# A change to a kernel

A Trainium2 kernel in raw Bass. Each change is traced through the code before it is run; then its result is given, and at the end why.

## The inputs

From the reference program:

~~~python
D_MODEL = 1024
BATCH = 1
SEQ = 512
DEPTH = 2
CHUNK = 64
N_META = 16
SSM_GROUP = 16
SSM_GROUPS = D_MODEL // SSM_GROUP
SSM_STATE = 64
SSM_DT_MIN = 1e-3
SSM_DT_MAX = 1e-1
N_HEADS = 16
N_KV_HEADS = 4
HEAD_DIM = 64
Q_PER_KV = N_HEADS // N_KV_HEADS
WINDOW = 128
WINDOW_CHUNKS = WINDOW // CHUNK
QKV_DIM = (N_HEADS + 2 * N_KV_HEADS) * HEAD_DIM
D_FF = -(-8 * D_MODEL // (3 * 256)) * 256
RMS_EPS = 1e-5
NEG_INF = -1e30
kernel_name = "interleaved_s5_swa_sink_hybrid"
_drawn_inputs = setup_inputs
def setup_inputs(seed: int = 0) -> dict:
    key = jax.random.key(seed)
    ks = jax.random.split(key, 24)
    n_ssm = (DEPTH + 1) // 2
    n_att = DEPTH // 2
    f32 = jnp.float32
    nrm = lambda k, shape, s: jax.random.normal(k, shape, f32) * s
    n_idx = jnp.arange(SSM_STATE, dtype=f32)
    return {
        "x": nrm(ks[0], (BATCH, SEQ, D_MODEL), 1.0),
        "meta_tokens": nrm(ks[1], (N_META, D_MODEL), 1.0),
        "ln_mix": 1.0 + nrm(ks[2], (DEPTH, D_MODEL), 0.02),
        "ln_ffn": 1.0 + nrm(ks[3], (DEPTH, D_MODEL), 0.02),
        "ssm_lam_re": -0.5 + nrm(ks[4], (n_ssm, SSM_GROUPS, SSM_STATE), 0.01),
        "ssm_lam_im": math.pi * n_idx[None, None, :] + nrm(ks[5], (n_ssm, SSM_GROUPS, SSM_STATE), 0.01),
        "ssm_log_dt": jax.random.uniform(ks[6], (n_ssm, SSM_GROUPS), f32,
                                         minval=math.log(SSM_DT_MIN), maxval=math.log(SSM_DT_MAX)),
        "ssm_b_re": nrm(ks[7], (n_ssm, SSM_GROUPS, SSM_STATE, SSM_GROUP), (2 * SSM_GROUP) ** -0.5),
        "ssm_b_im": nrm(ks[8], (n_ssm, SSM_GROUPS, SSM_STATE, SSM_GROUP), (2 * SSM_GROUP) ** -0.5),
        "ssm_c_re": nrm(ks[9], (n_ssm, SSM_GROUPS, SSM_GROUP, SSM_STATE), SSM_STATE ** -0.5),
        "ssm_c_im": nrm(ks[10], (n_ssm, SSM_GROUPS, SSM_GROUP, SSM_STATE), SSM_STATE ** -0.5),
        "ssm_d": nrm(ks[11], (n_ssm, D_MODEL), 1.0),
        "ssm_w_glu_a": nrm(ks[12], (n_ssm, D_MODEL, D_MODEL), D_MODEL ** -0.5),
        "ssm_w_glu_b": nrm(ks[13], (n_ssm, D_MODEL, D_MODEL), D_MODEL ** -0.5),
        "attn_w_qkv": nrm(ks[14], (n_att, D_MODEL, QKV_DIM), D_MODEL ** -0.5),
        "attn_b_qkv": nrm(ks[15], (n_att, QKV_DIM), 0.02),
        "attn_sinks": nrm(ks[16], (n_att, N_HEADS), 0.5),
        "attn_w_o": nrm(ks[17], (n_att, N_HEADS * HEAD_DIM, D_MODEL), (N_HEADS * HEAD_DIM) ** -0.5),
        "attn_b_o": nrm(ks[18], (n_att, D_MODEL), 0.02),
        "ffn_w_gate": nrm(ks[19], (DEPTH, D_MODEL, D_FF), D_MODEL ** -0.5),
        "ffn_w_up": nrm(ks[20], (DEPTH, D_MODEL, D_FF), D_MODEL ** -0.5),
        "ffn_w_down": nrm(ks[21], (DEPTH, D_FF, D_MODEL), D_FF ** -0.5),
        "ln_f": 1.0 + nrm(ks[22], (D_MODEL,), 0.02),
    }
def setup_inputs(seed=0):
    import zlib
    import numpy as np
    out = dict(_drawn_inputs(seed))
    spreads = {}
    factors = {'ln_mix': 5.061,
     'ln_ffn': 2.93,
     'ssm_lam_re': 64.0,
     'attn_b_qkv': 2.863,
     'attn_sinks': 64.0,
     'attn_b_o': 19.821,
     'ln_f': 7.964}
    for name, (base, spread) in spreads.items():
        noise = np.random.default_rng([zlib.crc32(name.encode()), seed]).standard_normal(out[name].shape)
        drawn = base * np.exp(spread * noise) if base else spread * noise
        out[name] = __import__('jax').numpy.asarray(drawn.astype(out[name].dtype))
    for name, factor in factors.items():
        out[name] = (out[name] * factor).astype(out[name].dtype)
    return out
~~~

## The kernel

This version passes the check below. Parts that the changes do not touch are left out, as marked.

~~~python
import math
from contextlib import ExitStack
import concourse.bass as bass
from concourse import mybir
F32 = mybir.dt.float32
F32R = mybir.dt.float32r
ALU = mybir.AluOpType
ACT = mybir.ActivationFunctionType
AX_X = mybir.AxisListType.X
P = 128
D = 1024
KB = D // P
SEQ, META = 512, 16
L = SEQ + META
HALF = L // 2
EPS = 1e-5
GROUPS, GROUP, STATE = 64, 16, 64
T = P // GROUP
C = L // T
CS = C - 1
PAIRS = GROUPS // 2
BATCHES = 8
TA = 8
PB = PAIRS // BATCHES
GB = 2 * PB
LOG2E = 1.0 / math.log(2.0)
ROUND = 1.5 * 2.0 ** 23
TWO_PI_HIGH = 6.28125
TWO_PI_LOW = 2 * math.pi - TWO_PI_HIGH
PI_BELOW = 3.1415925
LAM_NAMES = ("lam_bar_re", "lam_bar_im", "w_re", "w_im", "decay", "turn_re", "turn_im")
HEADS, KV_HEADS, HD = 16, 4, 64
CHUNK = 64
QB = 2 * CHUNK
BLOCKS = SEQ // QB
BAND = 2 * CHUNK
WIN = META + BAND
WINDOWS = SEQ // CHUNK - 1
HALVES = ((0, 0), (0, 1), (1, 0), (1, 1))
ROWS = 32
STEPS = KV_HEADS * BLOCKS
GLU_EARLY = 6
FIRST_QUERIES = 3
QUERY_STEPS = 2 * (KB - FIRST_QUERIES)
WO_STEPS = {QUERY_STEPS + i: (i % 2, 2 * (i // 2)) for i in range(STEPS - QUERY_STEPS)}
WO_EARLY = 2 * (len(WO_STEPS) // 2)
SCALE = 1.0 / math.sqrt(HD)
FF = -(-8 * D // (3 * 256)) * 256
FB = FF // P
DOWN_TILES = ((0, 6), (6, 6), (12, 5), (17, 5))
QUAD_GLU, N_GLU = 0, 4
QUAD_UP = (4, 28)
N_UP = FB // 2
QUAD_DOWN = (QUAD_UP[0] + N_UP, QUAD_UP[1] + N_UP)
N_DOWN = 4
QUAD_KV = QUAD_DOWN[0] + 2 * N_DOWN
QUAD_Q = QUAD_KV + 1
QUAD_WO = QUAD_Q + 2
assert QUAD_WO + 2 == QUAD_UP[1]
VEC = {"ln_ffn0": 0, "ln_mix1": 8, "ln_ffn1": 16, "ln_f": 24, "b_o": 32, "b_qkv": 40}
VECS = 52
STREAM_LINE, STREAM_SHIFT = 512, 256
FIRST = 256
def trunk(nc, x, meta_tokens, ln_mix, ln_ffn, lam_re, lam_im, log_dt, b_re, b_im, c_re, c_im,
          ssm_d, w_glu_a, w_glu_b, w_qkv, b_qkv, sinks, w_o, b_o, w_gate, w_up, w_down, ln_f, out):
    ctx = ExitStack()
    with ctx:
        def sb(name, shape, dt=F32, scope=ctx, align=32):
            return scope.enter_context(nc.sbuf_tensor(name, shape, dt, align_bytes=align))
        def streamed(name, shape, scope=ctx):
            sb(name + "_shift", [P, STREAM_SHIFT // 4], scope=scope, align=STREAM_LINE)
            return sb(name, shape, F32R, scope=scope)
        def sem(name):
            return ctx.enter_context(nc.semaphore(name))
# ... lines 75 to 82 left out
        ident = sb("ident", [P, P])
# ... lines 84 to 91 left out
        banks = ctx.enter_context(nc.psum_tensor("banks", [P, 8, 512], F32))
        y_dram = nc.dram_tensor("y_dram", (BATCHES, T, GROUP, GB, C), F32, kind="Internal").ap()
        k_dram = nc.dram_tensor("k_dram", (BATCHES, PB, 2, GROUP, 2 * T - 1, GROUP), F32, kind="Internal").ap()
# ... lines 95 to 105 left out
        table_t = sb("table_t", [P, 2, PAIRS, TA // 2], scope=early)
# ... lines 107 to 119 left out
        s5 = ExitStack()
        loaded = ExitStack()
        braw = {k: sb("raw_" + k, [PAIRS, 2 * STATE * GROUP], scope=loaded) for k in ("b_re", "b_im", "c_re", "c_im")}
        loaded.close()
        inj = sb("inj", [P, 2, PB, T, GROUP], scope=s5)
        inj_t = sb("inj_t", [P, PB, T, GROUP], scope=s5)
        inj_T = sb("inj_T", [P, PB, 2, P], scope=s5)
        read = sb("read", [P, 3, 2, PB, T + 1, GROUP], scope=s5)
        read_t = sb("read_t", [P, PB, T, GROUP], scope=s5)
        k_lag = sb("k_lag", [P, 2, T, GROUP], scope=s5)
        k_toep = sb("k_toep", [P, 2, GB, P], scope=s5)
        turn = sb("turn", [P, 2, 2, PB, CS], scope=s5)
        turn_t = sb("turn_t", [P, 2, PB, TA, TA], scope=s5)
        decay_row = sb("decay_row", [P, PB, CS], scope=s5)
        rows_only = ExitStack()
        u_row = sb("u_row", [C, 2, 16, T, GROUP], scope=rows_only)
        rows_only.close()
        z = sb("z", [P, 2, PB, CS], scope=s5)
        zt = sb("zt", [P, 2, PB, CS], scope=s5)
        zs = sb("zs", [P, 2, PB, CS], scope=s5)
        state = sb("state", [P, 2, PB, CS], scope=s5)
        y_act = sb("y_act", [P, 2, GB, C], scope=s5)
        y_feat = sb("y_feat", [P, 2, T, C], scope=s5)
        u_state = sb("u_state", [P, GROUPS, C], scope=s5)
        nat = {k: sb("nat_" + k, [P, PAIRS, GROUP], scope=s5) for k in ("b_re", "b_im", "c_re", "neg_c_im")}
        bbar_pair = sb("bbar_pair", [P, 2, PAIRS, 2 * GROUP], scope=s5)
        lam_t = sb("lam_t", [P, len(LAM_NAMES), PAIRS], scope=s5)
        powr = sb("powr", [P, 2, T + 1, PAIRS], scope=s5)
        fine = sb("fine", [P, 2, PAIRS, TA + 1], scope=s5)
        coarse = sb("coarse", [P, 2, PAIRS, TA + 1], scope=s5)
# ... lines 150 to 205 left out
        nat_tr, nat_copied, nat_ready = sem("nat_tr"), sem("nat_copied"), sem("nat_ready")
        x_squared, mean_ready0, rstd0 = sem("x_squared"), sem("mean_ready0"), sem("rstd0")
        res_t, res_copied, u_normed, u_tr, u_copied = sem("res_t"), sem("res_copied"), sem("u_normed"), sem("u_tr"), sem("u_copied")
        inj_ready, inj_tr, inj_copied = sem("inj_ready"), sem("inj_tr"), sem("inj_copied")
        turn_ready, read_ready = sem("turn_ready"), sem("read_ready")
        v_ready, v_taken, k_ready, k_copied, zeros_made = sem("v_ready"), sem("v_taken"), sem("k_ready"), sem("k_copied"), sem("zeros_made")
        d_ready, state_ready, y_ready, gelu_ready, y_placed, y_stored, bbar_placed = sem("d_ready"), sem("state_ready"), sem("y_ready"), sem("gelu_ready"), sem("y_placed"), sem("y_stored"), sem("bbar_placed")
        gt_rounded, gt_split, pairs_cleared = sem("gt_rounded"), sem("gt_split"), sem("pairs_cleared")
        fine_ready, powers_ready, k_stored, zeros_stored = sem("fine_ready"), sem("powers_ready"), sem("k_stored"), sem("zeros_stored")
# ... lines 215 to 217 left out
        o_ready, o_rounded, o_split = sem("o_ready"), sem("o_rounded"), sem("o_split")
        scaled_ready, out_tr, out_left, out_right = sem("scaled_ready"), sem("out_tr"), sem("out_left"), sem("out_right")
        block = ctx.enter_context(nc.Block())
        def parts_of(n):
            return [(0, FIRST, 512 - FIRST), (FIRST, L - FIRST, 0)] if n == L else [(META, SEQ, 0)]
        def bank_view(first, n):
            if n != L:
                return banks[:, first, 0:SEQ]
            return banks[:, first:first + 2, :].rearrange("p b c -> p (b c)")[:, 512 - FIRST:512 - FIRST + L]
        def tokens_of(ap, n):
            return ap if n == L else ap[:, META:L]
        def layer_rows(full, short, m, n):
            return rows(full, m, 0, L) if n == L else rows(short, m, 0, SEQ)
        def cols(ap, n):
            return ap.rearrange("p (h c) -> p h c", h=2) if n == L else ap[:, META:L]
        def norm_tiles(n):
            return (88, 6, 0) if n == L else (128, 4, META)
        def rows(ap, m, a=0, e=L):
            return ap[:, m, a:e] if isinstance(m, int) else ap[:, bass.ds(m, 1), a:e].rearrange("p o c -> p (o c)")
        def gain_of(name, m):
            return vecs[:, VEC[name] + m:VEC[name] + m + 1] if isinstance(m, int) else vecs[:, bass.ds(m + VEC[name], 1)]
        def rstd_banks(n):
            return banks[:, 6:8, 0:HALF] if n == L else banks[:, 7, :]
        def scores_of(s):
            b0 = 2 + 2 * (s % 2)
            return banks[:, b0:b0 + 2, 0:2 * WIN].rearrange("p h (c k) -> p h c k", c=2)
        def meta_of(s):
            b0 = 2 + 2 * (s % 2)
            return banks[0:2 * ROWS, b0:b0 + 2, 2 * WIN:2 * WIN + P]
        def heads_out(o, s):
            kv, b = s // BLOCKS, s % BLOCKS
            return o[:, 2 * kv:2 * kv + 2, b * QB:(b + 1) * QB].rearrange("p j (c q) -> p c j q", c=2)
        @block.sync
        def _(sp):
            def load_tile(quad, tile, src, rows=KB, wait=True):
                if wait:
                    sp.wait_ge(w_split, 4 * quad + 2 * tile - 2)
                sp.dma_start(raw[:, tile, 0:rows, :], src).then_inc(raw_loaded[tile], 16)
            def by_rows(w):
                return w.rearrange("(k p) n -> p k n", p=P)
# ... lines 258 to 308 left out
            def load_ffn(layer):
                with sp.Fori(0, N_UP, 1) as i:
                    load_tile(QUAD_UP[layer] + i, 0, by_rows(w_gate[layer])[:, :, bass.ds(i * (2 * P), 2 * P)])
                    load_tile(QUAD_UP[layer] + i, 1, by_rows(w_up[layer])[:, :, bass.ds(i * (2 * P), 2 * P)])
                with sp.Fori(0, N_DOWN, 1) as i:
                    for t, (k0, nk) in enumerate(DOWN_TILES):
                        load_tile(QUAD_DOWN[layer] + 2 * i + t // 2, t % 2,
                                  by_rows(w_down[layer])[:, k0:k0 + nk, bass.ds(i * (2 * P), 2 * P)], rows=nk)
# ... lines 317 to 336 left out
        def _(pool):
            steps = [0]
            def step(ins):
                ins.then_inc(pool_step, 1)
                steps[0] += 1
                pool.wait_ge(pool_step, steps[0])
# ... lines 343 to 355 left out
            def cmul(dr, di, ar, ai, br, bi, t0, t1):
                nc.gpsimd.tensor_tensor(dr, ar, br, ALU.mult)
                nc.gpsimd.tensor_tensor(t0, ai, bi, ALU.mult)
                nc.gpsimd.tensor_tensor(di, ar, bi, ALU.mult)
                step(nc.gpsimd.tensor_tensor(t1, ai, br, ALU.mult))
                nc.gpsimd.tensor_tensor(dr, dr, t0, ALU.subtract)
                step(nc.gpsimd.tensor_tensor(di, di, t1, ALU.add))
            def turns(b):
                pr = slice(b * PB, (b + 1) * PB)
                if b >= 2:
                    pool.wait_ge(state_ready, b - 1)
                if b >= 1:
                    pool.wait_ge(turn_ready, b)
                shape = [P, PB, TA, TA]
                fr, fi = (fine[:, i, pr, 0:TA].unsqueeze(2).to_broadcast(shape) for i in range(2))
                gr, gi = (coarse[:, i, pr, 0:TA].unsqueeze(3).to_broadcast(shape) for i in range(2))
                tr, ti = (turn[:, b % 2, i, :, 0:TA * TA].rearrange("p r (a f) -> p r a f", f=TA) for i in range(2))
                nc.gpsimd.tensor_tensor(tr, gr, fr, ALU.mult)
                nc.gpsimd.tensor_tensor(turn_t[:, 0], gi, fi, ALU.mult)
                nc.gpsimd.tensor_tensor(ti, gr, fi, ALU.mult)
                step(nc.gpsimd.tensor_tensor(turn_t[:, 1], gi, fr, ALU.mult))
                nc.gpsimd.tensor_copy(turn[:, b % 2, 0, :, TA * TA], coarse[:, 0, pr, TA])
                nc.gpsimd.tensor_copy(turn[:, b % 2, 1, :, TA * TA], coarse[:, 1, pr, TA])
                nc.gpsimd.tensor_tensor(tr, tr, turn_t[:, 0], ALU.subtract)
                nc.gpsimd.tensor_tensor(ti, ti, turn_t[:, 1], ALU.add).then_inc(turn_ready, 1)
            def reads(b):
                pr = slice(b * PB, (b + 1) * PB)
                if b >= 3:
                    pool.wait_ge(y_ready, b - 2)
                rr, ri = read[:, b % 3, 0], read[:, b % 3, 1]
                cr = nat["c_re"][:, pr, :].unsqueeze(2)
                ci = nat["neg_c_im"][:, pr, :].unsqueeze(2)
                shape = [P, PB, T, GROUP]
                lr = powr[:, 0, 1:T + 1, pr].rearrange("p t r -> p r t").unsqueeze(3).to_broadcast(shape)
                li = powr[:, 1, 1:T + 1, pr].rearrange("p t r -> p r t").unsqueeze(3).to_broadcast(shape)
                crb, cib = cr.to_broadcast(shape), ci.to_broadcast(shape)
                nc.gpsimd.tensor_copy(rr[:, :, 0, :], nat["c_re"][:, pr, :])
                nc.gpsimd.tensor_copy(ri[:, :, 0, :], nat["neg_c_im"][:, pr, :])
                nc.gpsimd.tensor_tensor(rr[:, :, 1:, :], crb, lr, ALU.mult)
                step(nc.gpsimd.tensor_tensor(read_t[:], cib, li, ALU.mult))
                nc.gpsimd.tensor_tensor(rr[:, :, 1:, :], rr[:, :, 1:, :], read_t[:], ALU.add)
                step(nc.gpsimd.tensor_tensor(ri[:, :, 1:, :], cib, lr, ALU.mult))
                step(nc.gpsimd.tensor_tensor(read_t[:], crb, li, ALU.mult))
                nc.gpsimd.tensor_tensor(ri[:, :, 1:, :], ri[:, :, 1:, :], read_t[:], ALU.subtract).then_inc(read_ready, 1)
            pool.wait_ge(nat_copied, 4)
            nc.gpsimd.memset(k_toep[:, 0], 0.0).then_inc(zeros_made, 1)
            pool.wait_ge(powers_ready, 1)
            reads(0)
# ... lines 404 to 412 left out
                         tab[:, 0, :, k:k + 1].to_broadcast(shape), tab[:, 1, :, k:k + 1].to_broadcast(shape),
                         table_t[:, 0, :, 0:k], table_t[:, 1, :, 0:k])
                    k *= 2
            pool.wait_ge(nat_ready, 1)
            turns(0)
            for b in range(1, BATCHES):
                turns(b)
                reads(b)
            def norm(index, n):
                tt, nt, _ = norm_tiles(n)
                pool.wait_ge(mean_taken, index + 1)
                nc.gpsimd.tensor_tensor(rstd[0:tt, 0:nt], mean_sq[0:tt, 0:nt], neg_half[0:tt, 0:nt],
                                        ALU.pow).then_inc(rstd_ready, 1)
            def feed_forward(layer, n, it0):
                a, e = (0, L) if n == L else (META, L)
                with pool.Fori(0, N_UP, 1) as i:
                    for j in range(2):
                        pool.wait_ge(gate_ready, 2 * i + (2 * it0 + j + 1))
                        nc.gpsimd.tensor_tensor(gate[:, j, a:e], gate[:, j, a:e], rstd_row[:, a:e], ALU.mult).then_inc(gate_scaled, 1)
# ... lines 432 to 440 left out
        def _(act):
            def round_weights(quad, off, wait=True):
                quad, off = quad + off // 4, off % 4
                slot, j = off // 2, off % 2
                act.wait_ge(raw_loaded[slot], 16 * (quad + 1))
                if wait:
                    act.wait_ge(w_used, 4 * quad + off - 1)
                nc.scalar.copy(w_high[:, j], raw[:, slot, :, j * P:(j + 1) * P]).then_inc(w_rounded, 1)
# ... lines 449 to 486 left out
            act.wait_ge(vecs_t, 1)
            nc.scalar.copy(vecs[:], banks[:, 4, 0:VECS]).then_inc(vecs_ready, 1)
            act.wait_ge(vecs_ready, 1)
            nc.scalar.mul(q_bias[:], vecs[:, VEC["b_qkv"]:VEC["b_qkv"] + KB], SCALE)
            def front(b):
                act.wait_ge(inj_tr, b + 1)
                if b >= 1:
                    act.wait_ge(v_ready, b)
                nc.scalar.copy(inj_T[:].rearrange("p r i n -> p (r i n)").rearrange("p (h n) -> p h n", h=2),
                               banks[:, 0:2, :]).then_inc(inj_copied, 1)
            def lags(b):
                act.wait_ge(k_ready, b + 1)
                if b >= 2:
                    act.wait_ge(k_stored, 16 * (b - 1))
                nc.scalar.copy(k_lag[:, b % 2].rearrange("p t c -> p (t c)"), banks[:, 4 + b % 2, 0:P]).then_inc(k_copied, 1)
            def gelu(b):
                act.wait_ge(y_ready, b + 1)
                if b >= 2:
                    act.wait_ge(y_stored, 16 * (b - 1))
                nc.scalar.activation(y_act[:, b % 2].rearrange("p (r j) c -> p j r c", j=2),
                                     banks[:, 6:8, 0:4 * C].rearrange("p j (r c) -> p j r c", r=PB),
                                     ACT.Gelu_apprx_tanh).then_inc(gelu_ready, 1)
            def store_outputs(b):
                act.wait_ge(gelu_ready, b + 1)
                nc.scalar.dma_start(y_dram[b].rearrange("s q g c -> (s q) (g c)"),
                                    y_act[:, b % 2].rearrange("p g c -> p (g c)")).then_inc(y_stored, 16)
            def load_outputs(b):
                act.wait_ge(y_stored, 16 * (b + 1))
                if b >= 2:
                    act.wait_ge(gt_split, b - 1)
                for g in range(GB):
                    nc.scalar.dma_start(y_feat[g * GROUP:(g + 1) * GROUP, b % 2],
                                        y_dram[b, :, :, g, :].rearrange("s q c -> q s c")).then_inc(y_placed, 16)
            def round_input(b):
                act.wait_ge(y_placed, 16 * GB * (b + 1))
                nc.scalar.copy(glu_high[:, b], y_feat[:, b % 2].rearrange("p s c -> p (s c)")).then_inc(gt_rounded, 1)
            front(0)
            lags(0)
            for b in range(BATCHES):
                if b + 1 < BATCHES:
                    front(b + 1)
                    if b >= 1:
                        load_outputs(b - 1)
                    lags(b + 1)
                else:
# ... lines 532 to 541 left out
            def updated(k, m, n, gain):
                act.wait_ge(added, k + 1)
                act.wait_ge(sq_added, k)
                a, e = (0, L) if n == L else (META, L)
                if gain != "ln_f":
                    x_m = rows(x1_high, m, 0, SEQ) if gain == "ln_ffn1" else rows(x_high, m, a, e)
                    nc.scalar.mul(x_m, rows(residual, m, a, e), gain_of(gain, m)).then_inc(x_rounded, 1)
                nc.scalar.activation(square[:, a:e], rows(residual, m, a, e), ACT.Square).then_inc(squared, 1)
            def gated(quad, it, func, n):
                for j in range(2):
                    act.wait_ge(w_used, 4 * quad + j + 1)
                    if it > 0:
                        act.wait_ge(up_taken, 2 * it - 1 + j)
                    nc.scalar.activation(tokens_of(gate[:, j], n), bank_view(2 * j, n), func).then_inc(gate_ready, 1)
                    round_weights(quad, 2 + j)
                for j in range(2):
                    round_weights(quad, 4 + j)
# ... lines 559 to 562 left out
            def spread_norm(index, n):
                act.wait_ge(rstd_spread, index + 1)
                nc.scalar.copy(cols(rstd_row[:], n), rstd_banks(n)).then_inc(rstd_copied, 1)
# ... lines 566 to 579 left out
                def down(i, last):
                    quad = QUAD_DOWN[layer] + 2 * i
                    for off in range(6):
                        round_weights(quad, 2 + off)
                    for j in range(2):
                        if not last:
                            round_weights(quad, 8 + j)
                        updated(2 * i + (adds0 + j), 2 * i + j, n, gain)
# ... lines 588 to 607 left out
            def query_block(i):
                kv, j = i // 2, i % 2
                act.wait_ge(q_scaled, i + 1)
                if kv >= 2:
                    act.wait_ge(scores_ready, (kv - 1) * BLOCKS)
                nc.scalar.activation(q_t[:, kv % 2, j, :], gate[:, j, 0:SEQ], ACT.Identity, scale=SCALE,
                                     bias=q_bias[:, i:i + 1]).then_inc(q_ready, 1)
            def exponentials(s):
                b = s % BLOCKS
                act.wait_ge(shifted, s + 1)
                for h, c in HALVES:
                    w = META + CHUNK if b == 0 and c == 0 else WIN
                    nc.scalar.activation(prob_e[:, h, c, 0:w], scores_of(s)[:, h, c, 0:w], ACT.Exp,
                                         bias=neg_max[:, s % 2, h, c:c + 1], accum_out=denom[:, s % 2, h, c:c + 1])
                nc.scalar.activation(sink_exp[:, s % 2], sink_exp[:, s % 2], ACT.Exp).then_inc(prob_ready, 1)
            def prob_transposed(s):
                act.wait_ge(prob_tr, s + 1)
                if s >= 2:
                    act.wait_ge(o_ready, s - 1)
                nc.scalar.copy(prob_tb[:, s % 2].rearrange("p i q -> p (i q)"), banks[:, 6, :])
                nc.scalar.copy(prob_tm[:, s % 2], meta_of(s)).then_inc(prob_t_ready, 1)
            def out_high(s):
                act.wait_ge(o_ready, s + 1)
                nc.scalar.copy(heads_out(o_high, s), banks[:, 7, 0:2 * P].rearrange("p (c j q) -> p c j q", c=2, j=2)).then_inc(o_rounded, 1)
# ... lines 632 to 663 left out
        def _(dve):
            steps = [0]
            def mark(ins):
                ins.then_inc(dve_step, 1)
                steps[0] += 1
            def step(ins):
                mark(ins)
                dve.wait_ge(dve_step, steps[0])
            def split_weights(quad, off):
                quad, off = quad + off // 4, off % 4
                slot, j = off // 2, off % 2
                dve.wait_ge(w_rounded, 4 * quad + (off + 1))
                nc.vector.tensor_tensor(w_low[:, j], raw[:, slot, :, j * P:(j + 1) * P], w_high[:, j],
                                        ALU.subtract).then_inc(w_split, 1)
            TT, TS, STT = nc.vector.tensor_tensor, nc.vector.tensor_scalar, nc.vector.scalar_tensor_tensor
# ... lines 679 to 708 left out
            def natural(i, k, sign):
                dve.wait_ge(nat_tr, i + 1)
                TS(nat[k][:].rearrange("p r q -> p q r"),
                   banks[:, 4 + i % 2, 0:GROUP * PAIRS].rearrange("p (q r) -> p q r", q=GROUP), sign, None, ALU.mult).then_inc(nat_copied, 1)
# ... lines 713 to 746 left out
            dve.wait_ge(lam_ready, 1)
            def cmul(dr, di, ar, ai, br, bi, t0, t1):
                TT(dr, ar, br, ALU.mult)
                TT(t0, ai, bi, ALU.mult)
                TT(di, ar, bi, ALU.mult)
                step(TT(t1, ai, br, ALU.mult))
                TT(dr, dr, t0, ALU.subtract)
                step(TT(di, di, t1, ALU.add))
# ... lines 755 to 763 left out
            step(nc.vector.memset(pow_t[:, 0, 0, 0:1], 0.0))
            nc.vector.memset(pow_t[:, 0, 0, 0:1], 0.0).then_inc(powers_ready, 1)
            dve.wait_ge(powers_ready, 1)
            dve.wait_ge(x_squared, T)
            TS(mean_sq[0:C, 0:T], mean_sq[0:C, 0:T], 1.0 / D, EPS, ALU.mult, ALU.add).then_inc(mean_ready0, 1)
            pow_v = pow_t[:].rearrange("p i k r -> p i (k r)").rearrange("p i (r k) -> p i r k", k=4)
            nc.vector.memset(fine[:, 0, :, 0:1], 1.0)
# ... lines 771 to 773 left out
            while k < TA:
# ... lines 775 to 778 left out
                k *= 2
            nc.vector.memset(pow_t[:, 0, 0, 0:1], 0.0).then_inc(fine_ready, 1)
            dve.wait_ge(nat_copied, 4)
            dve.wait_ge(gain_loaded, 32)
# ... lines 783 to 786 left out
            nat_t = turn_t[:].rearrange("p i r a f -> p (i r a f)").rearrange("p (r q) -> p r q", q=GROUP)
            step(TT(nat_t, nat["b_re"][:], wi, ALU.mult))
            TT(nat["b_re"][:], nat["b_re"][:], wr, ALU.mult)
            sc = inj_t[:].rearrange("p r s q -> p (r s q)").rearrange("p (r q) -> p r q", q=GROUP)
            step(TT(sc, nat["b_im"][:], wi, ALU.mult))
            step(TT(nat["b_re"][:], nat["b_re"][:], sc, ALU.subtract))
            step(TT(nat["b_im"][:], nat["b_im"][:], wr, ALU.mult))
            TT(nat["b_im"][:], nat["b_im"][:], nat_t, ALU.add).then_inc(nat_ready, 1)
            dve.wait_ge(nat_ready, 1)
            def make_injection(b):
                pr = slice(b * PB, (b + 1) * PB)
                shape = [P, PB, T, GROUP]
                lr = powr[:, 0, 0:T, pr].rearrange("p t r -> p r t").unsqueeze(3).to_broadcast(shape)
                li = powr[:, 1, 0:T, pr].rearrange("p t r -> p r t").unsqueeze(3).to_broadcast(shape)
                br = nat["b_re"][:, pr, :].unsqueeze(2).to_broadcast(shape)
                bi = nat["b_im"][:, pr, :].unsqueeze(2).to_broadcast(shape)
                if b >= 1:
                    dve.wait_ge(inj_tr, b)
                TT(inj[:, 0], br, lr, ALU.mult)
                step(TT(inj_t[:], bi, li, ALU.mult))
                TT(inj[:, 0], inj[:, 0], inj_t[:], ALU.subtract)
                step(TT(inj[:, 1], bi, lr, ALU.mult))
                step(TT(inj_t[:], br, li, ALU.mult))
                TT(inj[:, 1], inj[:, 1], inj_t[:], ALU.add).then_inc(inj_ready, 1)
            make_injection(0)
            dve.wait_ge(consts_loaded, 11 * 16)
            dve.wait_ge(consts_made, 1)
            step(TT(diag_mask[:], ident[0:2 * GROUP, 0:GROUP], ident[0:2 * GROUP, GROUP:2 * GROUP], ALU.add))
            step(TT(d_diag[:], d_diag[:], gain_diag[:], ALU.mult))
            TT(d_diag[:], d_diag[:], diag_mask[:].unsqueeze(1).to_broadcast([2 * GROUP, PAIRS, GROUP]), ALU.mult).then_inc(d_ready, 1)
            nc.vector.memset(decay_row[:], 0.0)
            flat = lambda ap: ap.rearrange("p r c -> p (r c)")
            def split_input(b):
                dve.wait_ge(gt_rounded, b + 1)
                TT(glu_low[:, b], y_feat[:, b % 2].rearrange("p s c -> p (s c)"), glu_high[:, b], ALU.subtract).then_inc(gt_split, 1)
            make_injection(1)
            for b in range(BATCHES):
                pr = slice(b * PB, (b + 1) * PB)
                step(nc.vector.tensor_copy(decay_row[:, :, 1:], lam_t[:, 4, pr].unsqueeze(2).to_broadcast([P, PB, CS - 1])))
                tr, ti = turn[:, b % 2, 0], turn[:, b % 2, 1]
                vr = banks[:, 2, 0:PB * CS].rearrange("p (r c) -> p r c", r=PB)
                vi = banks[:, 3, 0:PB * CS].rearrange("p (r c) -> p r c", r=PB)
                dve.wait_ge(turn_ready, b + 1)
                dve.wait_ge(v_ready, b + 1)
                TT(z[:, 0], vr, tr, ALU.mult)
                TT(zt[:, 0], vi, ti, ALU.mult)
                TT(z[:, 1], vi, tr, ALU.mult)
                TT(zt[:, 1], vr, ti, ALU.mult).then_inc(v_taken, 1)
                dve.wait_ge(v_taken, b + 1)
                TT(z[:, 0], z[:, 0], zt[:, 0], ALU.add)
                step(TT(z[:, 1], z[:, 1], zt[:, 1], ALU.subtract))
                for i in range(2):
                    ins = nc.vector.tensor_tensor_scan(flat(zs[:, i]), flat(decay_row[:]), flat(z[:, i]), 0.0, ALU.mult, ALU.add)
                step(ins)
                TT(zt[:, 0], zs[:, 0], tr, ALU.mult)
                TT(zt[:, 1], zs[:, 1], ti, ALU.mult)
                TT(z[:, 0], zs[:, 0], ti, ALU.mult)
                step(TT(z[:, 1], zs[:, 1], tr, ALU.mult))
                if b >= 1:
                    dve.wait_ge(y_ready, b)
                TT(state[:, 0], zt[:, 0], zt[:, 1], ALU.subtract)
                TT(state[:, 1], z[:, 0], z[:, 1], ALU.add).then_inc(state_ready, 1)
                if b + 2 < BATCHES:
                    make_injection(b + 2)
                if b >= 2:
                    split_input(b - 2)
                if b == BATCHES - 2:
                    dve.wait_ge(k_ready, BATCHES)
                    split_weights(QUAD_GLU, 0)
                    split_weights(QUAD_GLU, 1)
# ... lines 857 to 950 left out
            def query_block(i):
                dve.wait_ge(w_used, 4 * QUAD_Q + i + 1)
                if i < 2:
                    dve.wait_ge(kv_ready, 2)
                else:
                    dve.wait_ge(q_ready, i - 1)
                TT(gate[:, i % 2, 0:SEQ], banks[:, i % 2, :], rstd_row[:, META:], ALU.mult).then_inc(q_scaled, 1)
# ... lines 958 to 984 left out
            def out_low(s):
                dve.wait_ge(o_rounded, s + 1)
                TT(heads_out(o_low, s), banks[:, 7, 0:2 * P].rearrange("p (c j q) -> p c j q", c=2, j=2),
                   heads_out(o_high, s), ALU.subtract).then_inc(o_split, 1)
# ... lines 989 to 1016 left out
        def _(pe):
# ... lines 1018 to 1075 left out
            def injection(b):
                pe.wait_ge(inj_ready, b + 1)
                if b == 0:
                    pe.wait_ge(u_copied, 8)
                if b >= 1:
                    pe.wait_ge(inj_copied, b)
                for r_ in range(PB):
                    for i in range(2):
                        n = 2 * r_ + i
                        ins = nc.tensor.transpose(banks[:, n // 4, (n % 4) * P:(n % 4 + 1) * P],
                                                  inj[:, i, r_].rearrange("p s q -> p (s q)"), ident[:])
                ins.then_inc(inj_tr, 1)
            def additions(b):
                pe.wait_ge(inj_copied, b + 1)
                pe.wait_ge(u_copied, b + 1)
                if b >= 1:
                    pe.wait_ge(v_taken, b)
                for r_ in range(PB):
                    for j in range(2):
                        for i in range(2):
                            ins = nc.tensor.matmul(banks[j * STATE:(j + 1) * STATE, 2 + i, r_ * CS:(r_ + 1) * CS],
                                                   inj_T[:, r_, i, j * STATE:(j + 1) * STATE],
                                                   u_state[:, b * GB + 2 * r_ + j, 0:CS], start=True, stop=True)
                ins.then_inc(v_ready, 1)
            def lags(b):
                pe.wait_ge(read_ready, b + 1)
                if b == 0:
                    pe.wait_ge(d_ready, 1)
                    pe.wait_ge(bbar_placed, 1)
                    pe.wait_ge(vecs_ready, 1)
                if b >= 2:
                    pe.wait_ge(k_copied, b - 1)
                def lag_rows(r_):
                    return banks[r_ * 2 * GROUP:(r_ + 1) * 2 * GROUP, 4 + b % 2, 0:P]
                for i in range(2):
                    for r_ in range(PB):
                        ins = nc.tensor.matmul(lag_rows(r_), bbar_pair[:, i, b * PB + r_, :],
                                               read[:, b % 3, i, r_, 0:T].rearrange("p t q -> p (t q)"),
                                               start=i == 0, stop=i == 1)
                    if i == 0:
                        for r_ in range(PB):
                            nc.tensor.matmul(lag_rows(r_)[:, 0:GROUP], ident[0:2 * GROUP, 0:2 * GROUP], d_diag[:, b * PB + r_, :],
                                             start=False, stop=False)
                ins.then_inc(k_ready, 1)
            def outputs(b):
                pe.wait_ge(toep_placed, 16 * T * (b + 1))
                pe.wait_ge(state_ready, b + 1)
                if b >= 1:
                    pe.wait_ge(gelu_ready, b)
                for r_ in range(PB):
                    c0 = r_ * C
                    for j in range(2):
                        nc.tensor.matmul(banks[:, 6 + j, c0:c0 + C], k_toep[:, b % 2, 2 * r_ + j, :],
                                         u_state[:, b * GB + 2 * r_ + j, :], start=True, stop=False)
                    for i in range(2):
                        for j in range(2):
                            hs = slice(j * STATE, (j + 1) * STATE)
                            ins = nc.tensor.matmul(banks[:, 6 + j, c0 + 1:c0 + C],
                                                   read[hs, b % 3, i, r_, 1:T + 1].rearrange("p t q -> p (t q)"),
                                                   state[hs, i, r_, :], start=False, stop=i == 1)
                ins.then_inc(y_ready, 1)
            def early_glu(off):
                product(QUAD_GLU, off, 0, GLU_EARLY, glu_high, glu_low, 2 * off, L, stop=False, used=False,
                        each=lambda k: pe.wait_ge(gt_split, k + 1))
# ... lines 1140 to 1147 left out
                else:
                    early_glu(0)
                outputs(b)
            pe.wait_ge(v_taken, BATCHES)
            early_glu(1)
            for k in range(GLU_EARLY, KB):
                pe.wait_ge(gt_split, k + 1)
# ... lines 1155 to 1157 left out
            for i in range(N_GLU):
                for off in range(4):
# ... lines 1160 to 1163 left out
                    elif off == 3:
                        pe.wait_ge(gelu_ready, BATCHES)
                    product(QUAD_GLU + i, off, 0, KB, glu_high, glu_low, 2 * off, L)
            def mean(index, n):
                tt, nt, c0 = norm_tiles(n)
                pe.wait_ge(sq_added, KB * (index + 1))
                for t in range(nt):
                    ins = nc.tensor.matmul(banks[0:tt, 3 if index == 3 else 7, t:t + 1], sq_sum[:, c0 + t * tt:c0 + (t + 1) * tt], ones[:, 0:1],
                                           start=True, stop=True)
                ins.then_inc(mean_summed, 1)
            def spread(index, n):
                tt, nt, _ = norm_tiles(n)
                pe.wait_ge(diag_ready, index + 1)
                for t in range(nt):
                    o = rstd_banks(n)[:, t // 3, (t % 3) * tt:(t % 3 + 1) * tt] if n == L else rstd_banks(n)[:, t * tt:(t + 1) * tt]
                    ins = nc.tensor.matmul(o, ones[0:tt, :], diag[0:tt, t * tt:(t + 1) * tt], start=True, stop=True)
                ins.then_inc(rstd_spread, 1)
# ... lines 1181 to 1327 left out
_INS = ["x", "meta_tokens", "ln_mix", "ln_ffn", "ssm_lam_re", "ssm_lam_im", "ssm_log_dt", "ssm_b_re", "ssm_b_im",
        "ssm_c_re", "ssm_c_im", "ssm_d", "ssm_w_glu_a", "ssm_w_glu_b", "attn_w_qkv", "attn_b_qkv", "attn_sinks",
        "attn_w_o", "attn_b_o", "ffn_w_gate", "ffn_w_up", "ffn_w_down", "ln_f"]
def kernel(**inputs):
# ... lines 1332 to 1337 left out
    for name in _INS:
        a = _np.ascontiguousarray(inputs[name])
        arrays[f"in_{name}"] = a
        args.append(nc.dram_tensor(f"in_{name}", a.shape, _mybir.dt.from_np(a.dtype), kind="ExternalInput").ap())
    args.append(nc.dram_tensor("out", (1, SEQ, D), F32, kind="ExternalOutput").ap())
# ... lines 1343 to 1346 left out
~~~

## The check

Each version is built for the chip and then run in the instruction-level simulator with its race detector on. The run must end, and the outputs must be finite and agree with the reference within bounds. A version can fail by a data race, a semaphore race, a deadlock, NaN or inf, wrong values, a read of memory that it has not written, or a refusal by the build. The simulator fills memory that was never written with NaN and refuses most reads of bytes that still belong to an earlier tile.

## Change 1, to the kernel above

~~~diff
--- before.py
+++ after.py
@@ -121,8 +121,8 @@
         loaded = ExitStack()
         braw = {k: sb("raw_" + k, [PAIRS, 2 * STATE * GROUP], scope=loaded) for k in ("b_re", "b_im", "c_re", "c_im")}
         loaded.close()
-        inj = sb("inj", [P, 2, PB, T, GROUP], scope=s5)
-        inj_t = sb("inj_t", [P, PB, T, GROUP], scope=s5)
+        inj = sb("inj", [P, PB, 2, T, GROUP], scope=s5)
+        inj_t = sb("inj_t", [P, PB, 2, T, GROUP], scope=s5)
         inj_T = sb("inj_T", [P, PB, 2, P], scope=s5)
         read = sb("read", [P, 3, 2, PB, T + 1, GROUP], scope=s5)
         read_t = sb("read_t", [P, PB, T, GROUP], scope=s5)
@@ -130,13 +130,11 @@
         k_toep = sb("k_toep", [P, 2, GB, P], scope=s5)
         turn = sb("turn", [P, 2, 2, PB, CS], scope=s5)
         turn_t = sb("turn_t", [P, 2, PB, TA, TA], scope=s5)
-        decay_row = sb("decay_row", [P, PB, CS], scope=s5)
+        decay_row = sb("decay_row", [P, 2, PB, CS], scope=s5)
         rows_only = ExitStack()
         u_row = sb("u_row", [C, 2, 16, T, GROUP], scope=rows_only)
         rows_only.close()
-        z = sb("z", [P, 2, PB, CS], scope=s5)
         zt = sb("zt", [P, 2, PB, CS], scope=s5)
-        zs = sb("zs", [P, 2, PB, CS], scope=s5)
         state = sb("state", [P, 2, PB, CS], scope=s5)
         y_act = sb("y_act", [P, 2, GB, C], scope=s5)
         y_feat = sb("y_feat", [P, 2, T, C], scope=s5)
@@ -206,9 +204,10 @@
         nat_tr, nat_copied, nat_ready = sem("nat_tr"), sem("nat_copied"), sem("nat_ready")
         x_squared, mean_ready0, rstd0 = sem("x_squared"), sem("mean_ready0"), sem("rstd0")
         res_t, res_copied, u_normed, u_tr, u_copied = sem("res_t"), sem("res_copied"), sem("u_normed"), sem("u_tr"), sem("u_copied")
+        coarse_ready, rows_cleared, side_ready, starts_ready = sem("coarse_ready"), sem("rows_cleared"), sem("side_ready"), sem("starts_ready")
         inj_ready, inj_tr, inj_copied = sem("inj_ready"), sem("inj_tr"), sem("inj_copied")
         turn_ready, read_ready = sem("turn_ready"), sem("read_ready")
-        v_ready, v_taken, k_ready, k_copied, zeros_made = sem("v_ready"), sem("v_taken"), sem("k_ready"), sem("k_copied"), sem("zeros_made")
+        v_ready, k_ready, k_copied, zeros_made = sem("v_ready"), sem("k_ready"), sem("k_copied"), sem("zeros_made")
         d_ready, state_ready, y_ready, gelu_ready, y_placed, y_stored, bbar_placed = sem("d_ready"), sem("state_ready"), sem("y_ready"), sem("gelu_ready"), sem("y_placed"), sem("y_stored"), sem("bbar_placed")
         gt_rounded, gt_split, pairs_cleared = sem("gt_rounded"), sem("gt_split"), sem("pairs_cleared")
         fine_ready, powers_ready, k_stored, zeros_stored = sem("fine_ready"), sem("powers_ready"), sem("k_stored"), sem("zeros_stored")
@@ -218,6 +217,10 @@
         o_ready, o_rounded, o_split = sem("o_ready"), sem("o_rounded"), sem("o_split")
         scaled_ready, out_tr, out_left, out_right = sem("scaled_ready"), sem("out_tr"), sem("out_left"), sem("out_right")
         block = ctx.enter_context(nc.Block())
+        def power_view():
+            return banks[:, 5, :].rearrange("p (r i t) -> p r i t", i=2, t=T)
+        def state_banks():
+            return banks[:, 2:4, 0:PB * CS]
         def parts_of(n):
             return [(0, FIRST, 512 - FIRST), (FIRST, L - FIRST, 0)] if n == L else [(META, SEQ, 0)]
         def bank_view(first, n):
@@ -374,8 +377,6 @@
                 nc.gpsimd.tensor_tensor(turn_t[:, 0], gi, fi, ALU.mult)
                 nc.gpsimd.tensor_tensor(ti, gr, fi, ALU.mult)
                 step(nc.gpsimd.tensor_tensor(turn_t[:, 1], gi, fr, ALU.mult))
-                nc.gpsimd.tensor_copy(turn[:, b % 2, 0, :, TA * TA], coarse[:, 0, pr, TA])
-                nc.gpsimd.tensor_copy(turn[:, b % 2, 1, :, TA * TA], coarse[:, 1, pr, TA])
                 nc.gpsimd.tensor_tensor(tr, tr, turn_t[:, 0], ALU.subtract)
                 nc.gpsimd.tensor_tensor(ti, ti, turn_t[:, 1], ALU.add).then_inc(turn_ready, 1)
             def reads(b):
@@ -389,8 +390,6 @@
                 lr = powr[:, 0, 1:T + 1, pr].rearrange("p t r -> p r t").unsqueeze(3).to_broadcast(shape)
                 li = powr[:, 1, 1:T + 1, pr].rearrange("p t r -> p r t").unsqueeze(3).to_broadcast(shape)
                 crb, cib = cr.to_broadcast(shape), ci.to_broadcast(shape)
-                nc.gpsimd.tensor_copy(rr[:, :, 0, :], nat["c_re"][:, pr, :])
-                nc.gpsimd.tensor_copy(ri[:, :, 0, :], nat["neg_c_im"][:, pr, :])
                 nc.gpsimd.tensor_tensor(rr[:, :, 1:, :], crb, lr, ALU.mult)
                 step(nc.gpsimd.tensor_tensor(read_t[:], cib, li, ALU.mult))
                 nc.gpsimd.tensor_tensor(rr[:, :, 1:, :], rr[:, :, 1:, :], read_t[:], ALU.add)
@@ -413,6 +412,7 @@
                          tab[:, 0, :, k:k + 1].to_broadcast(shape), tab[:, 1, :, k:k + 1].to_broadcast(shape),
                          table_t[:, 0, :, 0:k], table_t[:, 1, :, 0:k])
                     k *= 2
+            nc.gpsimd.memset(table_t[:, 0, 0:1, 0:1], 0.0).then_inc(coarse_ready, 1)
             pool.wait_ge(nat_ready, 1)
             turns(0)
             for b in range(1, BATCHES):
@@ -494,11 +494,26 @@
                     act.wait_ge(v_ready, b)
                 nc.scalar.copy(inj_T[:].rearrange("p r i n -> p (r i n)").rearrange("p (h n) -> p h n", h=2),
                                banks[:, 0:2, :]).then_inc(inj_copied, 1)
+            def side(b):
+                pr = slice(b * PB, (b + 1) * PB)
+                if b == 0:
+                    act.wait_ge(coarse_ready, 1)
+                    act.wait_ge(rows_cleared, 1)
+                if b >= 2:
+                    act.wait_ge(state_ready, b - 1)
+                nc.scalar.copy(decay_row[:, b % 2, :, 1:], lam_t[:, 4, pr].unsqueeze(2).to_broadcast([P, PB, CS - 1]))
+                nc.scalar.copy(turn[:, b % 2, :, :, TA * TA], coarse[:, :, pr, TA]).then_inc(side_ready, 1)
+            def read_starts(b):
+                pr = slice(b * PB, (b + 1) * PB)
+                if b >= 3:
+                    act.wait_ge(y_ready, b - 2)
+                nc.scalar.copy(read[:, b % 3, 0, :, 0, :], nat["c_re"][:, pr, :])
+                nc.scalar.copy(read[:, b % 3, 1, :, 0, :], nat["neg_c_im"][:, pr, :]).then_inc(starts_ready, 1)
             def lags(b):
                 act.wait_ge(k_ready, b + 1)
                 if b >= 2:
                     act.wait_ge(k_stored, 16 * (b - 1))
-                nc.scalar.copy(k_lag[:, b % 2].rearrange("p t c -> p (t c)"), banks[:, 4 + b % 2, 0:P]).then_inc(k_copied, 1)
+                nc.scalar.copy(k_lag[:, b % 2].rearrange("p t c -> p (t c)"), banks[:, 4, 0:P]).then_inc(k_copied, 1)
             def gelu(b):
                 act.wait_ge(y_ready, b + 1)
                 if b >= 2:
@@ -520,11 +535,17 @@
             def round_input(b):
                 act.wait_ge(y_placed, 16 * GB * (b + 1))
                 nc.scalar.copy(glu_high[:, b], y_feat[:, b % 2].rearrange("p s c -> p (s c)")).then_inc(gt_rounded, 1)
+            read_starts(0)
+            read_starts(1)
             front(0)
             lags(0)
+            side(0)
             for b in range(BATCHES):
+                if b + 2 < BATCHES:
+                    read_starts(b + 2)
                 if b + 1 < BATCHES:
                     front(b + 1)
+                    side(b + 1)
                     if b >= 1:
                         load_outputs(b - 1)
                     lags(b + 1)
@@ -764,6 +785,7 @@
             step(nc.vector.memset(pow_t[:, 0, 0, 0:1], 0.0))
             nc.vector.memset(pow_t[:, 0, 0, 0:1], 0.0).then_inc(powers_ready, 1)
             dve.wait_ge(powers_ready, 1)
+            step(nc.vector.tensor_copy(power_view().rearrange("p r i t -> p i t r"), powr[:, :, 0:T, :]))
             dve.wait_ge(x_squared, T)
             TS(mean_sq[0:C, 0:T], mean_sq[0:C, 0:T], 1.0 / D, EPS, ALU.mult, ALU.add).then_inc(mean_ready0, 1)
             pow_v = pow_t[:].rearrange("p i k r -> p i (k r)").rearrange("p i (r k) -> p i r k", k=4)
@@ -787,7 +809,7 @@
             nat_t = turn_t[:].rearrange("p i r a f -> p (i r a f)").rearrange("p (r q) -> p r q", q=GROUP)
             step(TT(nat_t, nat["b_re"][:], wi, ALU.mult))
             TT(nat["b_re"][:], nat["b_re"][:], wr, ALU.mult)
-            sc = inj_t[:].rearrange("p r s q -> p (r s q)").rearrange("p (r q) -> p r q", q=GROUP)
+            sc = inj_t[:].rearrange("p r i s q -> p (r i s q)")[:, 0:PAIRS * GROUP].rearrange("p (r q) -> p r q", q=GROUP)
             step(TT(sc, nat["b_im"][:], wi, ALU.mult))
             step(TT(nat["b_re"][:], nat["b_re"][:], sc, ALU.subtract))
             step(TT(nat["b_im"][:], nat["b_im"][:], wr, ALU.mult))
@@ -795,26 +817,27 @@
             dve.wait_ge(nat_ready, 1)
             def make_injection(b):
                 pr = slice(b * PB, (b + 1) * PB)
-                shape = [P, PB, T, GROUP]
-                lr = powr[:, 0, 0:T, pr].rearrange("p t r -> p r t").unsqueeze(3).to_broadcast(shape)
-                li = powr[:, 1, 0:T, pr].rearrange("p t r -> p r t").unsqueeze(3).to_broadcast(shape)
-                br = nat["b_re"][:, pr, :].unsqueeze(2).to_broadcast(shape)
-                bi = nat["b_im"][:, pr, :].unsqueeze(2).to_broadcast(shape)
+                both = [P, PB, 2 * T, GROUP]
+                powers = power_view()[:, pr]
+                b_re = nat["b_re"][:, pr, :].unsqueeze(2)
+                b_im = nat["b_im"][:, pr, :].unsqueeze(2)
                 if b >= 1:
                     dve.wait_ge(inj_tr, b)
-                TT(inj[:, 0], br, lr, ALU.mult)
-                step(TT(inj_t[:], bi, li, ALU.mult))
-                TT(inj[:, 0], inj[:, 0], inj_t[:], ALU.subtract)
-                step(TT(inj[:, 1], bi, lr, ALU.mult))
-                step(TT(inj_t[:], br, li, ALU.mult))
-                TT(inj[:, 1], inj[:, 1], inj_t[:], ALU.add).then_inc(inj_ready, 1)
+                TT(inj[:].rearrange("p r i t q -> p r (i t) q"), powers.rearrange("p r i t -> p r (i t)").unsqueeze(3).to_broadcast(both),
+                   b_re.to_broadcast(both), ALU.mult)
+                step(TT(inj_t[:].rearrange("p r i t q -> p r (i t) q"), powers.rearrange("p r i t -> p r (i t)").unsqueeze(3).to_broadcast(both),
+                        b_im.to_broadcast(both), ALU.mult))
+                re, im = (inj[:, :, i].rearrange("p r t q -> p r (t q)") for i in range(2))
+                cross_re, cross_im = (inj_t[:, :, i].rearrange("p r t q -> p r (t q)") for i in range(2))
+                TT(re, re, cross_im, ALU.subtract)
+                TT(im, im, cross_re, ALU.add).then_inc(inj_ready, 1)
             make_injection(0)
             dve.wait_ge(consts_loaded, 11 * 16)
             dve.wait_ge(consts_made, 1)
             step(TT(diag_mask[:], ident[0:2 * GROUP, 0:GROUP], ident[0:2 * GROUP, GROUP:2 * GROUP], ALU.add))
             step(TT(d_diag[:], d_diag[:], gain_diag[:], ALU.mult))
             TT(d_diag[:], d_diag[:], diag_mask[:].unsqueeze(1).to_broadcast([2 * GROUP, PAIRS, GROUP]), ALU.mult).then_inc(d_ready, 1)
-            nc.vector.memset(decay_row[:], 0.0)
+            nc.vector.memset(decay_row[:], 0.0).then_inc(rows_cleared, 1)
             flat = lambda ap: ap.rearrange("p r c -> p (r c)")
             def split_input(b):
                 dve.wait_ge(gt_rounded, b + 1)
@@ -822,30 +845,24 @@
             make_injection(1)
             for b in range(BATCHES):
                 pr = slice(b * PB, (b + 1) * PB)
-                step(nc.vector.tensor_copy(decay_row[:, :, 1:], lam_t[:, 4, pr].unsqueeze(2).to_broadcast([P, PB, CS - 1])))
-                tr, ti = turn[:, b % 2, 0], turn[:, b % 2, 1]
-                vr = banks[:, 2, 0:PB * CS].rearrange("p (r c) -> p r c", r=PB)
-                vi = banks[:, 3, 0:PB * CS].rearrange("p (r c) -> p r c", r=PB)
+                tr, ti = (flat(turn[:, b % 2, i]).unsqueeze(1).to_broadcast([P, 2, PB * CS]) for i in range(2))
+                v, cross, out = state_banks(), zt[:].rearrange("p i r c -> p i (r c)"), state[:].rearrange("p i r c -> p i (r c)")
                 dve.wait_ge(turn_ready, b + 1)
+                dve.wait_ge(side_ready, b + 1)
                 dve.wait_ge(v_ready, b + 1)
-                TT(z[:, 0], vr, tr, ALU.mult)
-                TT(zt[:, 0], vi, ti, ALU.mult)
-                TT(z[:, 1], vi, tr, ALU.mult)
-                TT(zt[:, 1], vr, ti, ALU.mult).then_inc(v_taken, 1)
-                dve.wait_ge(v_taken, b + 1)
-                TT(z[:, 0], z[:, 0], zt[:, 0], ALU.add)
-                step(TT(z[:, 1], z[:, 1], zt[:, 1], ALU.subtract))
+                TT(cross, v, ti, ALU.mult)
+                step(TT(v, v, tr, ALU.mult))
+                TT(v[:, 0], v[:, 0], cross[:, 1], ALU.add)
+                step(TT(v[:, 1], v[:, 1], cross[:, 0], ALU.subtract))
                 for i in range(2):
-                    ins = nc.vector.tensor_tensor_scan(flat(zs[:, i]), flat(decay_row[:]), flat(z[:, i]), 0.0, ALU.mult, ALU.add)
+                    ins = nc.vector.tensor_tensor_scan(v[:, i], flat(decay_row[:, b % 2]), v[:, i], 0.0, ALU.mult, ALU.add)
                 step(ins)
-                TT(zt[:, 0], zs[:, 0], tr, ALU.mult)
-                TT(zt[:, 1], zs[:, 1], ti, ALU.mult)
-                TT(z[:, 0], zs[:, 0], ti, ALU.mult)
-                step(TT(z[:, 1], zs[:, 1], tr, ALU.mult))
+                TT(cross, v, ti, ALU.mult)
+                step(TT(v, v, tr, ALU.mult))
                 if b >= 1:
                     dve.wait_ge(y_ready, b)
-                TT(state[:, 0], zt[:, 0], zt[:, 1], ALU.subtract)
-                TT(state[:, 1], z[:, 0], z[:, 1], ALU.add).then_inc(state_ready, 1)
+                TT(out[:, 0], v[:, 0], cross[:, 1], ALU.subtract)
+                TT(out[:, 1], v[:, 1], cross[:, 0], ALU.add).then_inc(state_ready, 1)
                 if b + 2 < BATCHES:
                     make_injection(b + 2)
                 if b >= 2:
@@ -1083,13 +1100,13 @@
                     for i in range(2):
                         n = 2 * r_ + i
                         ins = nc.tensor.transpose(banks[:, n // 4, (n % 4) * P:(n % 4 + 1) * P],
-                                                  inj[:, i, r_].rearrange("p s q -> p (s q)"), ident[:])
+                                                  inj[:, r_, i].rearrange("p s q -> p (s q)"), ident[:])
                 ins.then_inc(inj_tr, 1)
             def additions(b):
                 pe.wait_ge(inj_copied, b + 1)
                 pe.wait_ge(u_copied, b + 1)
                 if b >= 1:
-                    pe.wait_ge(v_taken, b)
+                    pe.wait_ge(state_ready, b)
                 for r_ in range(PB):
                     for j in range(2):
                         for i in range(2):
@@ -1103,10 +1120,11 @@
                     pe.wait_ge(d_ready, 1)
                     pe.wait_ge(bbar_placed, 1)
                     pe.wait_ge(vecs_ready, 1)
-                if b >= 2:
-                    pe.wait_ge(k_copied, b - 1)
+                pe.wait_ge(starts_ready, b + 1)
+                if b >= 1:
+                    pe.wait_ge(k_copied, b)
                 def lag_rows(r_):
-                    return banks[r_ * 2 * GROUP:(r_ + 1) * 2 * GROUP, 4 + b % 2, 0:P]
+                    return banks[r_ * 2 * GROUP:(r_ + 1) * 2 * GROUP, 4, 0:P]
                 for i in range(2):
                     for r_ in range(PB):
                         ins = nc.tensor.matmul(lag_rows(r_), bbar_pair[:, i, b * PB + r_, :],
@@ -1148,7 +1166,7 @@
                 else:
                     early_glu(0)
                 outputs(b)
-            pe.wait_ge(v_taken, BATCHES)
+            pe.wait_ge(state_ready, BATCHES)
             early_glu(1)
             for k in range(GLU_EARLY, KB):
                 pe.wait_ge(gt_split, k + 1)
~~~

### Trace

1. Hunks in order.
- `inj` is reordered to `[P, PB, 2, T, GROUP]`. `inj_t` gains a factor 2.
- `decay_row` gains two slots. `z` and `zs` are deleted, after the `rows_only` scope.
- Semaphores `coarse_ready`, `rows_cleared`, `side_ready`, `starts_ready` are added. `v_taken` is removed.
- `power_view()` is PSUM bank 5. `state_banks()` is banks 2 and 3, columns 0:260.
- Pool loses the last turn column and the t=0 rows of `read`, and gains a memset raising `coarse_ready`.
- ACT gains `side` and `read_starts`. Its `lags` reads bank 4 only.
- DVE copies powers into bank 5, rewrites `make_injection`, and runs the state step in place in banks 2 and 3.
- PE changes the `inj` index, waits on `state_ready` for `v_taken`, waits on `starts_ready`, and uses bank 4 for all lags.

2. Injection arithmetic. `powers` for a batch is [P, 4, 2, 8]; merging (i t) gives 16, and `inj` merges to [P, 4, 16, 16]. Part 0 of `inj` is b_re·l_re and part 1 is b_re·l_im. `inj_t` holds b_im·l_re and b_im·l_im. `TT(re, re, cross_im, subtract)` gives b_re·l_re − b_im·l_im, and `TT(im, im, cross_re, add)` gives b_re·l_im + b_im·l_re. Both match the old sums. PE reads `inj[:, r_, i]`, the new order. Bank 5 needs 32·2·8 = 512 fp32, exactly 2 KiB. Each TT has one PSUM input, so the operands are legal.

3. State arithmetic. `cross` = v·ti with cross[0] = vr·ti and cross[1] = vi·ti; then v = v·tr. v[0] + cross[1] and v[1] − cross[0] match the old code. After the scan, v[0] − cross[1] and v[1] + cross[0] also match. `step` separates the product pair from its consumers. The scan writes its own fp32 input element by element, and column 0 of each pair keeps decay 0 from the memset. The single wait after the second scan covers both, since the VectorE queue is strict FIFO.

4. Does PE overwrite banks 2 and 3 early? `additions(b)` waits `state_ready >= b`. For b=1 that is the end of DVE batch 0; for b=4, the end of batch 3; for b=7, the end of batch 6. `pe.wait_ge(state_ready, BATCHES)` precedes `early_glu(1)`, which writes banks 2 and 3. No overlap there.

5. Can the waits form a cycle? DVE batch 0 needs `side_ready >= 1`. `side(0)` follows `lags(0)` and needs `coarse_ready` and `rows_cleared`. The memset raising the latter precedes `make_injection(1)`, and `lags(0)` needs `d_ready`, raised before it. In a middle trip, `side(4)` needs `state_ready >= 3`, whose DVE batch 2 needs only `side(2)`. `read_starts(4)` needs `y_ready >= 2`, an older output. `side(7)` needs `state_ready >= 6`. No cycle is visible in the printed lines.

6. Slot reuse on the ACT side. `read` slot b%3 is last read by `outputs(b-3)`, which raises `y_ready` to b−2: exactly the wait. `turn` and `decay_row` slot b%2 are last read in DVE batch b−2, covered by `state_ready >= b-1`. Pool and ACT write disjoint columns, 0:64 and 64, of `turn`. Lags now share bank 4, and PE waits `k_copied >= b`, the copy of batch b−1.

7. Is `nat` complete when `read_starts(0)` reads it? Its writer is DVE's `natural`, counted by `nat_copied`. Pool waited `nat_copied >= 4`; the printed ACT lines show only `vecs_t` and `vecs_ready` first. The PE waits before `vecs_t` and ACT's earlier lines are left out. This remains an open possibility, not a finding. Likewise, the bank 5 copy at `powers_ready` depends on hidden startup users of bank 5.

8. Where do the shifted buffers land? `rows_only` opens after `decay_row`, allocates `u_row`, and closes before its successors are allocated. The successors therefore start at the base of `u_row`. Is `u_row` still clear of `u_state`?
`u_row` is 2·16·8·16·4 = 16384 bytes per partition, on 66 partitions.

Old offsets from that base: `z`, `zt`, `zs`, `state` at 2080 bytes each reach 8320. `y_act` (2·8·66·4 = 4224) reaches 12544. `y_feat` (4224) reaches 16768. `u_state` starts at 16768, beyond 16384.

New offsets: `zt` reaches 2080, `state` 4160, `y_act` 8384, `y_feat` 12608. All are multiples of 32. `u_state` starts at 12608, so it overlaps the last 3776 bytes of `u_row`.

9. Which live data is that? One `u_row` slot is 16 groups of 512 bytes: slot 0 is 0:8192 and slot 1 is 8192:16384. The overlap covers local groups 8 (partly) through 15 of slot 1. In `u_state` a group is 66·4 = 264 bytes, so it covers groups 0 through 13 and part of 14, on partitions 0:66.
The names and shapes give the flow: normalized rows go to `u_row` (`u_normed`), are transposed (`u_tr`), and are copied to `u_state` (`u_copied`). `additions(b)` reads `u_state[:, b * GB + ...]` after `u_copied >= b+1`, so each count stands for eight groups. The first two copies fill groups 0:16, precisely the overlapping area.

10. Does anything separate these accesses? The two halves of `u_row` exist so that one is filled while the other is transposed and copied. Sixty-four groups over 16-group slots take four fills; slot 1 gets the second and fourth. The first copy into `u_state` writes 12608:14720 while slot 1 is being filled or awaits transposition. The second writes 14720:16832. The existing handoffs were made for `u_row` slots and transpose banks; the diff adds none between filling or transposing slot 1 and the `u_state` copies. The engines are independent, as the Trainium skill's architecture page says, so only semaphores could order them. The exact startup lines are left out, so which pair is first reported cannot be named.

11. If hidden waits did order the first pair, would it be benign? The last fill of slot 1, for groups 48:64, would then write over `u_state` groups 0:14 already copied. `injection(0)` waits `u_copied >= 8`, so `additions(0)` reads `u_state` only after that fill. Groups 0:8 would then be corrupted, giving wrong values. The overlap is harmful either way.

12. Space and earlier alias. The old `loaded` area is 32768 bytes. `inj` through `read_t` now end at 28160 and `k_lag` at 29184, so `turn` still lies past it. Net growth is 2048 + 1040 − 4160, negative, so space is no issue.

13. Weighing. The arithmetic, the PSUM handoff and the slot waits of the steady loop close. The deletion of `z` and `zs` slides `u_state` into live `u_row` memory, which is certain from the sizes. The race detector should meet an unordered pair between the slot 1 fill or transpose and the `u_state` copies. A refused read of `u_state` groups 0:8, whose bytes the last fill of `u_row` slot 1 has written, is the fallback if startup waits happen to order everything. Step 7 would also be a data race. The forecast is a data race during startup.

Verdict before the run: it fails with a data race (chance of passing: 9 in 100).

### Result

The version failed with a data race.

~~~text
RaceCondition: Single-core race (core 0)
WRITE(u_state) without proper synchronization with prior op WRITE(u_row) which is Activation instruction #27, but this WRITE is only synchronized with Activation instructions through #26.
Prior Instruction I-655 : ACT Activation out=[dt.float32@u_row_set+2160:[[4096, 66], [128, 16], [1, 16]]] in=[dt.float32@xt_set+256:[[8192, 66], [1, 256]], 0, dt.float32@rstd_set:[[8, 66], [1, 1]], 0] func=ActivationFunctionType.Identity 
Current Instruction I-664 : ACT TensorCopy wait:S[u_tr]>=1 out=[dt.float32@u_state_set:[[4224, 128], [1, 528]]] in=[dt.float32@banks_set:[[4096, 128], [512, 2], [1, 264]]]  update:S[u_copied]++1
~~~

## Trying a fix

Steps 8 to 10 found this: I-664 copies into `u_state`, which starts 12608 bytes into `u_row`, while I-655 fills `u_row` slot 1. At least 3776 more bytes are needed below `u_state`. `inj_T` supplies 4096 and, being written only after `inj_tr`, may share that memory.

~~~diff
--- before.py
+++ after.py
@@ -124,5 +124,4 @@
         inj = sb("inj", [P, PB, 2, T, GROUP], scope=s5)
         inj_t = sb("inj_t", [P, PB, 2, T, GROUP], scope=s5)
-        inj_T = sb("inj_T", [P, PB, 2, P], scope=s5)
         read = sb("read", [P, 3, 2, PB, T + 1, GROUP], scope=s5)
         read_t = sb("read_t", [P, PB, T, GROUP], scope=s5)
@@ -135,4 +134,5 @@
         u_row = sb("u_row", [C, 2, 16, T, GROUP], scope=rows_only)
         rows_only.close()
+        inj_T = sb("inj_T", [P, PB, 2, P], scope=s5)
         zt = sb("zt", [P, 2, PB, CS], scope=s5)
         state = sb("state", [P, 2, PB, CS], scope=s5)
~~~

`u_state` now starts at 16704, past the 16384 bytes of `u_row`, and total space does not grow. `inj_T` is written after `injection(0)` has waited for `u_copied >= 8`. `turn` starts at 33280, still past the 32768 bytes of `loaded`. What could still fail is the unseen ordering of `nat` before `read_starts(0)`, another startup user of bank 5, or a later buffer over the moved tensors. A pass is somewhat more likely than not. Chance of passing: 66 in 100.

The patched version passed the check.

The pass confirms that `u_state` at 16704 is clear of the 16384 bytes of `u_row`, and that `inj_T` may lie there instead, in the simulator; the patched version was not run on a chip. The patch cures the fault by placement alone: it adds no wait and gives up no part of the change. That the eighth count of `u_copied` ends every use of `u_row`, on which the new place of `inj_T` rests, depends on startup lines that are left out. The forecast's three open risks raised no complaint. No other printed place needs the same mend.

## Why change 1 failed

The rule comes from the message: an ACT write over bytes of an earlier write needs that write's proven completion, even when the earlier write is ACT's own. The wait of the copy proves ACT only through instruction #26, and I-655, which writes part of slot 1, is #27.

Before the change no order was needed, because `z` and `zs` were spacers as well as work buffers: they kept `u_state` 384 bytes past the end of `u_row`.

A chip would likely be harmed even if ACT's strict FIFO keeps this pair in order. The later fill of slot 1, needed for groups 48:64, would overwrite `u_state` groups 0:14 and part of 14 before `additions(0)` reads them (not run).

The trace in hindsight. The forecast was right. Step 8 decided it with correct byte sums, and steps 9 to 11 traced the harm.

Step 9 is false in "precisely the overlapping area": groups 0:16 span 12608 to 16832, while the overlap ends at 16384, inside group 14, so group 15 lies outside. Two harmless slips came earlier. Step 1 says that `decay_row` gains two slots, but it gains one and then has two. Step 2 says that each TT has one PSUM input, but only the first two in `make_injection` do, and its last two read SBUF alone; the operands are legal all the same. In step 5, "needs only `side(2)`" holds among the calls of `side` alone: DVE batch 2 also waits on `turn_ready`, `v_ready` and `y_ready`. No cycle follows from these.

Step 10 argued from "The engines are independent", but the reported pair is two ACT instructions. Its doubt about which pair comes first is settled by the message.

Steps 9 to 11 took the fill order from names, since the startup lines are left out. The doubts of step 7, `nat` in `read_starts(0)` and the early users of bank 5, raised no complaint in the patched version, which keeps those lines; that settles them for the simulator alone.

To carry over. When a buffer is deleted or resized after a scope that is closed while its tensor is still in use, add up the bytes of every later buffer from that base and check which ones now fall inside the live tensor. One that does is safe where its first write is ordered after the last use of the bytes it covers, as the write of the moved `inj_T` is.
